# A change to a kernel

A Trainium2 kernel in Tile for eight cores. Each change is traced through the code before it is run; then its result is given, and at the end why.

## The inputs

From the reference program:

~~~python
D_MODEL = 1024
BATCH = 1
SEQ = 512
DEPTH = 2
GRID_W = 64
CTX_LEN = 256
EPS = 1e-6
D_BRANCH = D_MODEL // 2
N_BRANCH = 3
HEAD_DIM = 64
ATT_HEADS = D_BRANCH // HEAD_DIM
ATT_KV_HEADS = ATT_HEADS // 4
WINDOW = 128
ATT_BLOCK = 128
ROPE_BASE = 10000.0
HG_DK = 128
HG_HEADS = D_BRANCH // HG_DK
HG_DV = D_BRANCH // HG_HEADS
HG_CHUNK = 64
MLP_CHUNK = 128
MLP_GROUP_DIM = 128
MLP_GROUPS = D_BRANCH // MLP_GROUP_DIM
D_FF = -(-8 * D_MODEL // (3 * 256)) * 256
IN_SPLITS = (ATT_HEADS * HEAD_DIM, ATT_KV_HEADS * HEAD_DIM, ATT_KV_HEADS * HEAD_DIM,
             D_BRANCH, D_BRANCH, D_BRANCH, D_BRANCH, D_BRANCH,
             D_BRANCH, D_BRANCH, N_BRANCH * D_MODEL)
D_IN = sum(IN_SPLITS)
kernel_name = "hybrid_gated_parallel_dit_block"
_drawn_inputs = setup_float32
def setup_float32(seed: int = 0) -> dict:
    key = jax.random.key(0)
    ks = jax.random.split(key, 24)
    nrm = lambda k, shape, s: jax.random.normal(k, shape, jnp.float32) * s
    D = D_MODEL
    return {
        'x': nrm(ks[0], (BATCH, SEQ, D), 1.0),
        'c': nrm(ks[1], (BATCH, D), 1.0),
        'ctx': nrm(ks[2], (BATCH, CTX_LEN, D), 1.0),
        'c_ctx': nrm(ks[3], (D,), 1.0),
        'w_ada': nrm(ks[4], (DEPTH, D, 6 * D), 0.5 * D ** -0.5),
        'b_ada': nrm(ks[5], (DEPTH, 6 * D), 0.02),
        'norm1_g': 1.0 + nrm(ks[6], (DEPTH, D), 0.02),
        'norm2_g': 1.0 + nrm(ks[7], (DEPTH, D), 0.02),
        'w_in': nrm(ks[8], (DEPTH, D, D_IN), D ** -0.5),
        'attn_sink': nrm(ks[9], (DEPTH, ATT_HEADS), 1.0),
        'hg_lb_logits': nrm(ks[10], (DEPTH, 2, D_BRANCH), 1.0),
        'hg_norm_g': 1.0 + nrm(ks[11], (DEPTH, D_BRANCH), 0.02),
        'mlp_v_norm_g': 1.0 + nrm(ks[12], (DEPTH, D_BRANCH), 0.02),
        'mlp_v_norm_b': nrm(ks[13], (DEPTH, D_BRANCH), 0.02),
        'mlp_ws': nrm(ks[14], (DEPTH, MLP_GROUPS, MLP_CHUNK, MLP_CHUNK), MLP_CHUNK ** -0.5),
        'mlp_bs': 1.0 + nrm(ks[15], (DEPTH, MLP_GROUPS, MLP_CHUNK), 0.02),
        'w_branch': nrm(ks[16], (DEPTH, N_BRANCH, D_BRANCH, D), D_BRANCH ** -0.5),
        'w_out': nrm(ks[17], (DEPTH, D, D), D ** -0.5),
        'w_ffn_gate': nrm(ks[18], (DEPTH, D, D_FF), D ** -0.5),
        'w_ffn_up': nrm(ks[19], (DEPTH, D, D_FF), D ** -0.5),
        'w_ffn_down': nrm(ks[20], (DEPTH, D_FF, D), D_FF ** -0.5),
        'final_norm_g': 1.0 + nrm(ks[21], (D,), 0.02),
    }
def setup_float32(seed=0):
    import zlib
    import numpy as np
    out = dict(_drawn_inputs(seed))
    spreads = {}
    factors = {'ctx': 3.551,
     'norm1_g': 5.764,
     'norm2_g': 6.793,
     'attn_sink': 8.0,
     'hg_lb_logits': 8.0,
     'hg_norm_g': 8.0,
     'mlp_v_norm_g': 8.0,
     'mlp_v_norm_b': 8.0,
     'mlp_bs': 8.0,
     'final_norm_g': 2.743}
    for name, (base, spread) in spreads.items():
        noise = np.random.default_rng([zlib.crc32(name.encode()), seed]).standard_normal(out[name].shape)
        drawn = base * np.exp(spread * noise) if base else spread * noise
        out[name] = __import__('jax').numpy.asarray(drawn.astype(out[name].dtype))
    for name, factor in factors.items():
        out[name] = (out[name] * factor).astype(out[name].dtype)
    return out
def setup_inputs():
    return {k: jnp.asarray(v).astype(jnp.bfloat16) for k, v in setup_float32(0).items()}
~~~

## The kernel

This version passes the check below. Parts that the changes do not touch are left out, as marked.

~~~python
import numpy as np
import ml_dtypes
import concourse.bass as bass
from concourse import mybir
BF = mybir.dt.bfloat16
F32 = mybir.dt.float32
ALU = mybir.AluOpType
ACT = mybir.ActivationFunctionType
AX = mybir.AxisListType
G8 = [list(range(8))]
ALL = ("core_a", "core_b", "hbm")
EPS = 1e-6
# ... lines 13 to 26 left out
def _consts():
    i = np.arange(128)
    I, Pp = i[:, None], i[None, :]
# ... lines 30 to 49 left out
        lev.append(np.concatenate(blocks, axis=1))
        msk.append(np.concatenate(masks, axis=1))
# ... lines 52 to 66 left out
    ident = np.eye(128, dtype=np.float32)
# ... lines 68 to 70 left out
    misc = np.concatenate([sel, ident, mleft, mright], axis=1).astype(ml_dtypes.bfloat16)
# ... lines 72 to 83 left out
def kernel(tc, ins, outs):
# ... lines 85 to 97 left out
    with st:
        P1 = st.enter_context(tc.sbuf_pool(name="p1", bufs=1))
# ... lines 100 to 102 left out
        def bank(name, tag, dt=F32):
            return PS.tile([128, 512 if dt == F32 else 1024], dt, name=name, tag=tag, bufs=2)
        def bank2(name):
            return PS.tile([128, 2, 512], F32, name=name, tag="sp", bufs=1)
        def t1(shape, dt, name, **kw):
            return P1.tile(shape, dt, name=name, tag=name, **kw)
        def bc(ap, axis, shape):
            return ap.unsqueeze(axis).to_broadcast(shape)
# ... lines 111 to 114 left out
        mm = nc.tensor.matmul
        V = nc.vector
        A_ = nc.scalar
        def set_ln():
            A_.preload_act_table_set("natural_log_exp_and_others")
        def set_et():
            A_.preload_act_table_set("exp_and_others")
# ... lines 122 to 127 left out
        misc = t1([128, 640], BF, "misc")
        A_.dma_start(out=misc[:, 256:640], in_=misc_d[:, 256:640])
        A_.dma_start(out=vrow[0:8, :], in_=ins["c"][0].rearrange("(k p) -> k p", p=128))
        A_.dma_start(out=vrow[8:16, :], in_=ins["c_ctx"][:].rearrange("(k p) -> k p", p=128))
        A_.dma_start(out=vrow[16:18, :], in_=ins["b_ada"][0, bass.ds(pid * 256, 256)].rearrange("(k p) -> k p", p=128))
        A_.dma_start(out=vrow[18:34, :], in_=ins["norm1_g"][:].rearrange("l (k p) -> (l k) p", p=128))
        ident = misc[:, 256:384]
        mleft = misc[:, 384:512]
        mright = misc[:, 512:640]
        ADA = {"a": (0, 0, 2, "wbc", 16), "b": (0, 2048, 4, "SC", 66), "c": (1, 0, 6, "SA", 70)}
        wada = {}
        def load_ada(key, on=None):
            l, c0, nb, tg, _ = ADA[key]
# ... lines 141 to 145 left out
        brow = P1.tile([1, 772], BF, name="brow", tag="vn")
        wR = [None, None]
        wA = [None, None]
        wG = [None, None]
        def cols(l, dst, off, n, on=None):
            v = ins["w_in"][l].rearrange("(k p) n -> p k n", p=128)
            hold(nc.sync.dma_start(out=dst, in_=v[:, :, bass.ds(off, n)]), on)
        def load_winR(l, on=None):
# ... lines 154 to 159 left out
        def load_winV(l, on=None):
            cols(l, wR[l][:, :, 64:128], 3840 + pid * 64, 64, on)
            cols(l, wR[l][:, :, 0:64], 640 + d_kv * 64, 64, on)
        def load_winA(l, on=None):
# ... lines 164 to 172 left out
        def load_winG(l, on=None):
# ... lines 174 to 183 left out
        for (key, n) in (("mlp_bs", 128), ("mlp_v_norm_g", 64), ("mlp_v_norm_b", 64), ("hg_lb_logits", 128), ("attn_sink", 1)):
# ... lines 185 to 188 left out
        wsr = t1([128, 2, 128], BF, "wsr")
# ... lines 190 to 205 left out
            w = P1.tile([128, 8, 1024], BF, name=f"wo{l}", tag="SA")
# ... lines 207 to 225 left out
        ones1 = t1([1, 128], BF, "ones1")
# ... lines 227 to 234 left out
        SEG = [(0, 64, 0), (64, 96, 1)]
        xT = t1([128, 8, 96], F32, "xT")
        for h in range(2):
            pt = bank(f"xt{h}", "b1", BF)
# ... lines 239 to 242 left out
        def collect(groups, stream):
            sync = []
            for sends, acq in groups:
                sync += acq
            with tc.collective(replica_groups=G8, shared_outs=sync, sems=len(groups), stream=stream) as cc:
                tots = []
                for (sends, acq), rv in zip(groups, cc.sems):
                    tot = 0
                    for (o, i, mode) in sends:
                        if mode == "agk":
                            tot += cc.remote_dma_broadcast_einops(o, i, remote_sem=rv, repeat="R p k n -> S p k R n")
                        elif mode == "ag":
                            tot += cc.remote_dma_broadcast_einops(o, i, remote_sem=rv, repeat="R p f -> S p R f")
                        else:
                            tot += cc.remote_dma_broadcast_einops(o, i, remote_sem=rv, rearrange="R p S f -> S p R f")
                    tots.append(tot)
                for (sends, acq), rv, tot in zip(groups, cc.sems, tots):
                    cc.wait_inc(rv, tot, acquire=acq)
        adaS = [{}, {}]
        adav = {}
        def ada(key):
            l, c0, nb, _, bo_ = ADA[key]
            ps = bank(f"ada{key}", "pt")
            for i in range(nb):
                for k in range(8):
                    mm(ps[:, 2 * i:2 * i + 2], wada[key][:, k, i * 128:(i + 1) * 128], scT[:, k, :], start=(k == 0), stop=(k == 7))
            mine = P1.tile([128, 2 * nb], F32, name=f"adam{key}", tag=f"adam{key}")
            V.tensor_tensor(mine[:].rearrange("p (i w) -> p i w", w=2), ps[:, 0:2 * nb].rearrange("p (i w) -> p i w", w=2),
                            bc(vv(bo_, nb), 2, [128, nb, 2]), ALU.add)
            allv = P1.tile([128, 8, 2 * nb], F32, name=f"adaa{key}", tag=f"adaa{key}")
            collect([([(allv[:], mine[:], "ag")], [allv[:]])], "ada")
            adav[key] = allv[:].rearrange("p r (i w) -> p (r i) w", w=2).rearrange("p (v j) w -> p v j w", j=8)
        def ada_1(key):
            l = ADA[key][0]
            v = adav[key]
            A1 = P1.tile([128, 8, 2], F32, name=f"A1_{l}", tag=f"A1_{l}")
            V.scalar_tensor_tensor(A1[:], v[:, 1], 1.0, bc(n1g[l], 2, [128, 8, 2]), ALU.add, ALU.mult)
            adaS[l].update(A1=A1, B1=v[:, 0])
        def ada_2(key):
            l = ADA[key][0]
            v = adav[key]
            o = 0 if key == "b" else 2
            A2 = P1.tile([128, 8, 2], F32, name=f"A2_{l}", tag=f"A2_{l}")
            V.scalar_tensor_tensor(A2[:], v[:, o + 2], 1.0, bc(n2g[l], 2, [128, 8, 2]), ALU.add, ALU.mult)
            gg = P1.tile([128, 2, 8, 2], F32, name=f"gg_{l}", tag=f"gg_{l}")
            V.tensor_scalar(gg[:, 0], v[:, o], 0.5, None, ALU.mult)
            V.tensor_scalar(gg[:, 1], v[:, o + 3], 0.5, None, ALU.mult)
            adaS[l].update(A2=A2, B2=v[:, o + 1], g1=gg[:, 0], g2=gg[:, 1])
        def warm(n):
# ... lines 292 to 297 stand in the diff
            sq = P1.tile([128, 8, hi - lo], BF, name=f"sq{w}", tag=f"sq{w}")
            for h in range(2):
                A_.activation(sq[:, 4 * h:4 * h + 4], xT[:, 4 * h:4 * h + 4, lo:hi], ACT.Square)
            sqt[w] = sq
        def norm_rs(w):
            lo, hi, _ = SEG[w]
            n = hi - lo
            ps = bank("nps", "b1")
            for k in range(8):
                mm(ps[:, 0:n], onesD[:], sqt[w][:, k, :], start=(k == 0), stop=(k == 7))
            rs = P1.tile([128, n], F32, name=f"rs{w}", tag=f"rs{w}")
            rsqrt(rs[:], ps[:, 0:n])
            rst[w] = rs
        def norm_xa(w, A):
            lo, hi, _ = SEG[w]
            n = hi - lo
            xa = P1.tile([128, 8, n], F32, name=f"xa{w}", tag=f"xa{w}")
            V.tensor_tensor(xa[:], xT[:, :, lo:hi], bc(A[:, :, w], 2, [128, 8, n]), ALU.mult)
# ... lines 316 to 333 left out
        for w in range(2):
            lo, hi, _ = SEG[w]
# ... lines 336 to 338 left out
            V.tensor_tensor(hs[:], xT[:, :, lo:hi], bc(rst[w][:], 1, [128, 8, n]), ALU.mult)
            hraw.append(hs)
        vT = t1([128, 76], F32, "vT")
        pv = bank("pv", "pt", BF)
        nc.tensor.transpose(pv[:, 0:34], vrow[:], ident[0:34, 0:34])
# ... lines 344 to 349 left out
        cth = t1([128, 16], F32, "cth")
        A_.activation(cth[:], vv(0, 16), ACT.Exp, scale=-1.0)
        V.tensor_scalar(cth[:], cth[:], UMAX, 1.0, ALU.min, ALU.add)
        V.reciprocal(cth[:], cth[:])
# ... lines 354 to 360 stand in the diff
        hgh = t1([128, 2, 4], F32, "hgh")
        def late_vectors():
            pv = bank("pv", "pt", BF)
            nc.tensor.transpose(pv[:, 0:42], wrow[:], ident[0:42, 0:42])
            V.tensor_copy(vT[:, 34:76], pv[:, 0:42])
            V.tensor_scalar(hgh[:].rearrange("p l h -> p (l h)"), vv(50, 8), 0.5, None, ALU.mult)
        hT = [hx0, hc0]
        first = None
        def modulate(w, k, eng):
            h_ = hT[w]
            a_, b_ = adaS[0]["A1"][:, k, w:w + 1], adaS[0]["B1"][:, k, w:w + 1]
            if eng == "v":
                return V.tensor_scalar(h_[:, k, :], h_[:, k, :], a_, b_, ALU.mult, ALU.add)
            return A_.activation(h_[:, k, :], h_[:, k, :], ACT.Identity, scale=a_, bias=b_)
        for k in (0, 1, 2, 3, 4):
            first = modulate(0, k, "v")
        for k in (5, 6, 7):
            modulate(0, k, "a")
# ... lines 379 to 385 stand in the diff
                V.tensor_copy(bcs[:, o:o + n], pb[:, 0:n])
        bsb = [bcs[:, 0:128], bcs[:, 128:256]]
        vgb = [bcs[:, 256:320], bcs[:, 320:384]]
# ... lines 389 to 395 left out
        hold(nc.sync.dma_start(out=misc[:, 0:256], in_=misc_d[:, 0:256]), first)
# ... lines 397 to 412 left out
        def layer(l, hx, hc):
            need = l == 0
            S = adaS[l]
            W = 96 if need else 64
            LO = 0 if need else 2
            wr, wa = wR[l], wA[l]
            segs = SEG if need else SEG[:1]
            rv = P1.tile([128, 6, 256], BF, name="rv", tag="rv")
# ... lines 421 to 426 left out
            def lhs(tt, k):
                return hc[:, k, 128 * tt:128 * tt + 128] if tt < 2 else hx[:, k, 128 * (tt - 2):128 * (tt - 1)]
            def rowp(tt, tag):
                ps = bank("rowp", tag)
                for t in (tt, tt + 1):
                    o = (t - tt) * 256
                    for k in range(8):
                        i_ = mm(ps[:, o:o + 256], lhs(t, k), wr[:, k, 128:384], start=(k == 0), stop=(k == 7))
                        mark.setdefault("first", i_)
                        if tt < 2:
                            mark.setdefault("ctx", i_)
                pv_ = ps[:].rearrange("p (t n) -> p t n", t=2)
                A_.activation(u[:, tt:tt + 2, :], pv_[:, :, 128:256], ACT.Exp, scale=-1.0)
                V.tensor_copy(rv[:, tt:tt + 2, 128:256], pv_[:, :, 0:128])
            def rowv(a, b, tag):
                ps = bank("rowv", tag)
                for t in range(a, b):
# ... lines 444 to 451 stand in the diff
                if l == 1:
                    lu = P1.tile([128, 4, 128], F32, name="lu", tag="scr3", bufs=2)
# ... lines 454 to 471 stand in the diff
            rowp(2, "pa")
            if need:
                for k in (0, 1, 2, 3, 4):
                    modulate(1, k, "v")
                for k in (5, 6, 7):
                    modulate(1, k, "a")
# ... lines 478 to 498 stand in the diff
                load_br(1, mark["ctx"])
                load_wo(1, mark["ctx"])
                load_winG(1, mark["ctx"])
                load_brc(1, mark["ctx"])
            px = projx(wa, 0, "pa")
            xc = P1.tile([128, 512], BF, name="xc", tag="xc")
# ... lines 505 to 510 stand in the diff
                for tt in range(a, b):
                    nc.tensor.transpose(pk[:, (tt - a) * 128:(tt - a + 1) * 128], kr[:, tt, :], ident)
                A_.copy(kT[:, a * 128:b * 128], pk[:, 0:(b - a) * 128])
# ... lines 514 to 523 stand in the diff
            for tt in range(6):
                mm(pe_[:, 1, 256 + tt:257 + tt], nhi[:, tt, :], lev[:, 1152:1153], start=True, stop=True)
            ke = P1.tile([128, 6, 128], BF, name="ke", tag="ke")
            A_.activation(ke[:, 2:6, :], pe_[:, 0, :].rearrange("p (t n) -> p t n", t=4), ACT.Exp, scale=-1.0)
            A_.activation(ke[:, 0:2, :], pe_[:, 1, 0:256].rearrange("p (t n) -> p t n", t=2), ACT.Exp, scale=-1.0)
# ... lines 529 to 543 stand in the diff
            for dst, o, tg in ((aq, 0, "b1"), (ak, 128, "pa")):
                pr = bank("pr", tg)
                mm(pr[0:64, :], misc[:, o:o + 64], xc[:], start=True, stop=False)
                mm(pr[0:64, :], misc[:, o + 64:o + 128], xs[:], start=False, stop=True)
                A_.copy(dst[:], pr[0:64, :])
            pr = bank("pr", "pt")
            mm(pr[0:64, 0:256], misc[:, 128:192], qkc[:], start=True, stop=True)
            A_.copy(akc[:], pr[0:64, 0:256])
            ag_src = P1.tile([64, 8, 2, W], BF, name=f"ag_src{W}", tag="ag_src")
            c_src = P1.tile([128, 8, W], BF, name=f"c_src{W}", tag="c_src")
            o_src = P1.tile([128, 8, W], BF, name=f"o_src{W}", tag="o_src")
            g_src = P1.tile([128, 8, 3, W], BF, name=f"g_src{W}", tag="g_src")
            g_d = P1.tile([128, 8, 3, W], BF, name=f"g_d{W}", tag="g_d")
# ... lines 557 to 559 left out
            cuT = P1.tile([128, 768], BF, name="cuT", tag="cuT")
            tb = P1.tile([64, 768], F32, name="tb", tag="scr3", bufs=2)
            kvs = P1.tile([128, 6, 128], F32, name="kvs", tag="scr3", bufs=2)
            Sst = P1.tile([128, 6, 128], F32, name="Sst", tag="e1")
            Sin = P1.tile([128, 6, 128], BF, name="Sin", tag="Sin")
            GP = nc.gpsimd
            def states():
                for (a, b) in ((2, 6), (0, 2)):
# ... lines 568 to 574 stand in the diff
                    if i == 0:
                        V.memset(Sst[:, 0, :], 0.0)
                    if need or i >= 2:
                        GP.tensor_copy(Sin[:, bass.ds(ci, 1), :].rearrange("p a n -> p (a n)"), Sst[:, i, :])
                    if i < 5:
                        V.scalar_tensor_tensor(Sst[:, i + 1, :], Sst[:, i, :], Dt[:, bass.ds(ci, 1)],
                                               kvs[:, bass.ds(ci, 1), :].rearrange("p a n -> p (a n)"), ALU.mult, ALU.add)
            def f_bgcu(c):
                ps = projc(wa, 2, "b1") if c else projx(wa, 2, "b1")
# ... lines 584 to 591 stand in the diff
                A_.activation(g_src[:, :, b, lo:hi], ps[:, 0:n].rearrange("p (s w) -> p s w", s=8), ACT.Tanh, scale=0.5)
            def mlp_norm():
                sm = P1.tile([128, 6, 2], F32, name="sm", tag="sm")
                V.tensor_reduce(sm[:].rearrange("p t w -> p (t w)"), sta[:].rearrange("p r f -> p f r"), AX.X, ALU.add)
# ... lines 596 to 599 left out
                V.tensor_scalar(var[:], var[:], 0.0, EPS, ALU.max, ALU.add)
                nc.gpsimd.tensor_tensor(var[:], var[:], nhalf[:].to_broadcast([128, 6]), ALU.pow)
                mark["sm"], mark["var"] = sm, var
            def mlp_norm2():
                sm, var = mark["sm"], mark["var"]
                vn = P1.tile([128, 6, 64], F32, name="vn", tag="vn")
                V.tensor_tensor(vn[:], cvv, bc(sm[:, :, 0], 2, [128, 6, 64]), ALU.subtract)
                vb = P1.tile([128, 6, 64], BF, name="vb", tag="vb")
                V.tensor_tensor(vb[:], vn[:], bc(var[:], 2, [128, 6, 64]), ALU.mult)
                mark["vn"] = vb
            def mlp_norm3():
                vn = mark["vn"]
                V.tensor_tensor(vn[:], vn[:], bc(vgb[l], 1, [128, 6, 64]), ALU.mult)
                vnb = P1.tile([128, 6, 64], BF, name="vnb", tag="vnb")
                V.tensor_tensor(vnb[:], vn[:], bc(vbb[l], 1, [128, 6, 64]), ALU.add)
                mark["vnb"] = vnb
            def mlp_out():
                vnb = mark["vnb"]
                for (a, b, lo, hi) in ((2, 6, 0, 64), (0, 2, 64, 96)) if need else ((2, 6, 0, 64),):
# ... lines 619 to 635 stand in the diff
                qc = qT[:, tt * 128:(tt + 1) * 128]
                kc = kT[:, tt * 128:(tt + 1) * 128]
                for h in range(2):
                    pa = bank("parg", "pa")
                    mark["args"] = mm(pa[:], nhi[:, tt, :], lev[:, 512 * h:512 * h + 512], start=True, stop=True)
# ... lines 641 to 647 stand in the diff
                qc = qT[:, tt * 128:(tt + 1) * 128]
                kc = kT[:, tt * 128:(tt + 1) * 128]
                att = P2.tile([128, 8, 128], BF, name="att", tag="att")
                for h in range(2):
                    pt = bank("patt", "pt")
                    for a in range(4 * h, 4 * h + 4):
                        mm(pt[:, (a % 4) * 128:(a % 4 + 1) * 128], EK[:, a, :] if a < 7 else kc, EQ[:, a, :] if a < 7 else qc,
# ... lines 655 to 663 stand in the diff
                if tt < 2:
                    A_.activation(o_src[:, 4 * tt:4 * tt + 4, 64:96], po[:, 0:128].rearrange("p (s w) -> p s w", s=4), ACT.Copy, scale=QS)
                else:
                    A_.activation(o_src[:, 2 * (tt - 2):2 * (tt - 2) + 2, 0:64], po[:, 0:128].rearrange("p (s w) -> p s w", s=2), ACT.Copy, scale=QS)
            Pms, PTs = {}, {}
            def locs_of(qi):
                j = qi - 2
                return [t for t in (j - 1, j, j + 1) if 0 <= t < 4] if qi >= 2 else []
            def at_score(qi):
                j = qi - 2
                locs = locs_of(qi)
                qa = aq[:, j * 128:(j + 1) * 128] if qi >= 2 else qkc[0:64, qi * 128:(qi + 1) * 128]
                nk = len(locs) + 2
                sp = bank2("sp")
                sf = sp[:].rearrange("p a n -> p (a n)")
                if locs:
# ... lines 680 to 682 left out
                    mm(sf[:, 0:nl_], qa, ak[:, locs[0] * 128:locs[0] * 128 + nl_], start=True, stop=not (ml or mr), skip_group_check=True)
                    if ml:
                        mm(sf[:, 0:128], ident, mleft, start=False, stop=not mr, skip_group_check=True)
# ... lines 686 to 688 left out
                for u_ in range(2):
                    mm(sf[:, c0 + 128 * u_:c0 + 128 * u_ + 128], qa, akc[:, 128 * u_:128 * u_ + 128], start=True, stop=True)
                nkk = nk * 128
                mm(sf[:, nkk:nkk + 1], ones1[:], sink8[:, l:l + 1], start=True, stop=True)
                mx = P2.tile([128, 1], F32, name="mx", tag="mx")
                V.tensor_reduce(mx[:], sf[:, 0:nkk + 1], AX.X, ALU.max)
# ... lines 695 to 698 left out
                A_.activation(Pm[:, 0:nkk + 1], sf[:, 0:nkk + 1], ACT.Exp, bias=nb[:], scale=0.125, accum_out=den[:])
                Pms[qi] = (Pm, den, nkk)
            def at_norm(qi):
                Pm, den, nkk = Pms[qi]
                V.reciprocal(den[:], den[:])
                V.tensor_scalar(Pm[:, 0:nkk], Pm[:, 0:nkk], den[:], None, ALU.mult)
                Pms[qi] = Pm
            def at_tr(qi):
                nk = len(locs_of(qi)) + 2
                pp = bank("pp", "b1", BF)
                for a in range(nk):
                    nc.tensor.transpose(pp[:, a * 128:(a + 1) * 128], Pms[qi][:, a * 128:(a + 1) * 128], ident)
# ... lines 711 to 798 stand in the diff
            orr = P1.tile([128, 4, W], F32, name=f"orr{W}", tag="kT")
            bT = P1.tile([128, 4, W], BF, name=f"bT{W}", tag="xs")
            mT = P1.tile([128, 8, W], BF, name=f"mT{W}", tag="qT")
            odv = o_d[:].rearrange("p (h e) w -> p h e w", e=2)
            gdv = g_d[:].rearrange("p r b w -> p (r b) w").rearrange("p (b j) w -> p b j w", b=3)
            bgh = P1.tile([128, 4, W], F32, name=f"bgh{W}", tag="scr3", bufs=2)
            def ro_pre(w):
                lo, hi, _ = SEG[w]
                n = hi - lo
                V.tensor_tensor(bgh[:, :, lo:hi], ag_d[:].rearrange("p r b w -> p r b w")[:, 1:9:2, 1, lo:hi],
                                bc(hgh[:, l, :], 2, [128, 4, n]), ALU.mult)
            def ro_sum(w):
                lo, hi, _ = SEG[w]
                V.tensor_tensor(os_[:, :, lo:hi], odv[:, :, 0, lo:hi], odv[:, :, 1, lo:hi], ALU.add)
                V.tensor_tensor(osq[:, :, lo:hi], os_[:, :, lo:hi], os_[:, :, lo:hi], ALU.mult)
                V.tensor_tensor(os_[:, :, lo:hi], os_[:, :, lo:hi], bgh[:, :, lo:hi], ALU.mult)
            def ro_rs(w):
                lo, hi, _ = SEG[w]
                n = hi - lo
                ph = bank("ph", "b1")
                phv = ph[:, 0:4 * n].rearrange("p (h w) -> p h w", h=4)
                for h in range(4):
                    mm(phv[:, h], onesH[:], osq[:, h, lo:hi], start=True, stop=True)
                A_.activation(orr[:, :, lo:hi], phv, ACT.Ln, bias=epsT[:])
                A_.activation(orr[:, :, lo:hi], orr[:, :, lo:hi], ACT.Exp, scale=-0.5)
            def ro_b(w):
                lo, hi, _ = SEG[w]
                V.tensor_tensor(bT[:, :, lo:hi], os_[:, :, lo:hi], orr[:, :, lo:hi], ALU.mult)
            gms = {}
            def mg_ac(w, j0, jn, tag):
                lo, hi, _ = SEG[w]
# ... lines 830 to 840 left out
                def evac():
                    V.scalar_tensor_tensor(gm[:, 0, j0:j0 + jn], gdv[:, 0, j0:j0 + jn, lo:hi], 1.0, pyv[:, 0], ALU.add, ALU.mult)
                    V.scalar_tensor_tensor(gm[:, 1, j0:j0 + jn], gdv[:, 2, j0:j0 + jn, lo:hi], 1.0, pyv[:, 1], ALU.add, ALU.mult)
                    V.tensor_tensor(gm[:, 0, j0:j0 + jn], gm[:, 0, j0:j0 + jn], gm[:, 1, j0:j0 + jn], ALU.add)
                return evac
            def mg_b(w, tags):
                lo, hi, _ = SEG[w]
# ... lines 848 to 859 left out
            def resid(w, views, g):
                lo, hi, _ = SEG[w]
                n = hi - lo
                for (j0, jn, pv_) in views:
                    tmp = P1.tile([128, 8, n], F32, name=f"rt{w}", tag="scr3", bufs=2)
                    V.tensor_tensor(tmp[:, j0:j0 + jn], pv_, bc(g[:, j0:j0 + jn, w], 2, [128, jn, n]), ALU.mult)
                    V.tensor_tensor(xT[:, j0:j0 + jn, lo:hi], xT[:, j0:j0 + jn, lo:hi], tmp[:, j0:j0 + jn], ALU.add)
            def outp(w, nk, pick, g, tags, mid=None):
                lo, hi, _ = SEG[w]
                n = hi - lo
                jn = 8 // len(tags)
                for t_, tg in enumerate(tags):
                    p1_ = bank("pwo", tg)
                    v_ = p1_[:, 0:jn * n].rearrange("p (j w) -> p j w", j=jn)
                    for j in range(t_ * jn, t_ * jn + jn):
# ... lines 875 to 877 left out
                        if mid is not None and j == 1:
                            mid()
                    resid(w, [(t_ * jn, jn, v_)], g)
            def outp_parts(w, parts, pick, g, tags):
                n = SEG[w][1] - SEG[w][0]
                jn = 8 // len(tags)
                vs = [bank("pwo", tg)[:, 0:jn * n].rearrange("p (j w) -> p j w", j=jn) for tg in tags]
                for pi, (a, b) in enumerate(parts):
                    for t_ in range(len(tags)):
                        for j in range(t_ * jn, t_ * jn + jn):
                            for k in range(a, b):
                                lw, rh = pick(j, k)
                                mm(vs[t_][:, j - t_ * jn], lw, rh, start=(pi == 0 and j == t_ * jn and k == a),
# ... lines 891 to 893 left out
            def wout(w):
                lo, hi, _ = SEG[w]
                outp(w, 8, lambda j, k: (wo[l][:, k, j * 128:(j + 1) * 128], mT[:, k, lo:hi]), S["g1"], (("pt", "pt"), ("b1",))[w])
            ev0 = mg_ac(0, 0, 4, "pt")
            for w in range(len(segs)):
                ro_pre(w)
# ... lines 900 to 916 stand in the diff
            if need:
                mg_b(1, ("b1",))
            xa = norm_xa(0, S["A2"])
# ... lines 920 to 922 left out
            if need:
                wout(1)
                norm_sq(1)
# ... lines 926 to 932 stand in the diff
            for (lo, hi, w) in segs:
                n = hi - lo
                N = 8 * n
# ... lines 936 to 939 left out
                for i in range(3):
                    M = 128 if i < 2 else 96
                    pg = bank("pg", "pa")
                    pu = bank("pu", "pt")
                    for (pp_, gu) in ((pg, 0), (pu, 1)):
                        for k in range(8):
                            i_ = mm(pp_[0:M, 0:N], wg[l][:, k, gu, i * 128:i * 128 + M], hsrc[:, k, :], start=(k == 0), stop=(k == 7))
                            if ffirst is None and (gu == 1 or not need):
# ... lines 948 to 950 left out
                    th = P2.tile([128, 512], F32, name="th", tag="E")
                    A_.activation(th[0:M, 0:N], pg[0:M, 0:N], ACT.Tanh, scale=0.5)
                    V.scalar_tensor_tensor(th[0:M, 0:N], th[0:M, 0:N], 1.0, pg[0:M, 0:N], ALU.add, ALU.mult)
# ... lines 954 to 966 left out
            set_ln()
            def down(w, mid=None):
# ... lines 969 to 972 left out
                outp(w, 24, pick, S["g2"], (("b1", "b1"), ("pa", "pt"))[w], mid) if need else outp_parts(w, ((0, 16), (16, 24)), pick, S["g2"], ("b1", "b1"))
            down(0)
            if not need:
# ... lines 976 to 980 left out
            def mid():
                norm_rs(0)
                res.append(norm_send(0, xa, S1["B1"]))
            down(1, mid)
            hx = res[0]
            norm_sq(1)
# ... lines 987 to 992 stand in the diff
        norm_sq(0)
        xa = P1.tile([128, 8, 64], F32, name="xa0", tag="xa0")
        V.tensor_tensor(xa[:], xT[:, :, 0:64], bc(fng, 2, [128, 8, 64]), ALU.mult)
# ... lines 996 to 998 left out
        for h in range(2):
            V.tensor_tensor(fo[:, 4 * h:4 * h + 4], xa[:, 4 * h:4 * h + 4], bc(rst[0][:], 1, [128, 4, 64]), ALU.mult)
            pf = bank("pf", "b1", BF)
            for k in range(4):
                nc.tensor.transpose(pf[0:64, k * 128:(k + 1) * 128], fo[:, 4 * h + k, :], ident)
            fr = P1.tile([64, 512], BF, name=f"fr{h}", tag=("xc", "xs")[h])
            if h == 0:
                A_.copy(fr[:], pf[0:64, 0:512])
# ... lines 1007 to 1009 left out
            groups.append(([(fa[:], fr[:], "ag")], [fa[:]], fa))
        collect([g_[0:2] for g_ in groups], "main")
        for h in range(2):
            (nc.sync, nc.scalar)[h].dma_start(out=outs[0][0].rearrange("(r p) n -> p r n", r=8)[:, :, 512 * h:512 * h + 512], in_=groups[h][2][:])
~~~

## The check

Each version is built for the chip and then run in the instruction-level simulator with its race detector on. The run must end, and the outputs must be finite and agree with the reference within bounds. A version can fail by a data race, a semaphore race, a deadlock, NaN or inf, wrong values, a read of memory that it has not written, or a refusal by the build. The simulator fills memory that was never written with NaN and refuses most reads of bytes that still belong to an earlier tile. Tile gives a tile its slot at its first write; tiles of one tag take their slots in the order in which the code first writes them, while other ready work may be reordered; a deadlock over slots is found when the kernel is built.

## Change 1, to the kernel above

~~~diff
--- before.py
+++ after.py
@@ -292,6 +292,10 @@
             pz = bank("pz", "b1")
             for _ in range(n):
                 mm(pz[:], ident, lev[:, 0:512], start=True, stop=True)
+        def warm0(n):
+            pz = bank("pz", "b1")
+            for _ in range(n):
+                mm(pz[:, 0:384], ident, misc[:, 256:640], start=True, stop=True)
         sqt, rst = {}, {}
         def norm_sq(w):
             lo, hi, _ = SEG[w]
@@ -354,7 +358,9 @@
         scT = t1([128, 8, 2], BF, "scT")
         V.tensor_tensor(scT[:].rearrange("p k w -> p w k"), cth[:].rearrange("p (w k) -> p w k", w=2),
                         vv(0, 16).rearrange("p (w k) -> p w k", w=2), ALU.mult)
+        warm0(8)
         ada("a")
+        warm0(13)
         hx0 = gather(0, hraw[0])
         hc0 = gather(1, hraw[1])
         ada_1("a")
@@ -379,7 +385,6 @@
         bcs = t1([128, 768], BF, "bcs")
         sink8 = t1([1, 2], BF, "sink8")
         def row_consts():
-            V.tensor_scalar(sink8[:], brow[0:1, 768:770], 8.0, None, ALU.mult)
             for (o, n) in ((0, 512), (512, 256)):
                 pb = bank("pbc", "b1")
                 mm(pb[:, 0:n], ones1[:], brow[0:1, o:o + n], start=True, stop=True)
@@ -444,8 +449,8 @@
                     o = (t - a) * 128
                     for k in range(8):
                         mm(ps[:, o:o + 128], lhs(t, k), wr[:, k, 0:128], start=(k == 0), stop=(k == 7))
-                V.tensor_copy(rv[:, a:b, 0:128], ps[:, 0:(b - a) * 128].rearrange("p (t n) -> p t n", n=128))
-            def fgate(a, b):
+                return lambda: V.tensor_copy(rv[:, a:b, 0:128], ps[:, 0:(b - a) * 128].rearrange("p (t n) -> p t n", n=128))
+            def fgate(a, b, hook=None):
                 n = b - a
                 V.tensor_scalar(u[:, a:b], u[:, a:b], UMAX, None, ALU.min)
                 A_.activation(nl[:, a:b], u[:, a:b], ACT.Ln, bias=1.0)
@@ -454,18 +459,22 @@
                     V.tensor_tensor(lu[:, 0:n], u[:, a:b], bc(lbv[:], 1, [128, n, 128]), ALU.mult)
                 A_.activation(e1[:, a:b], nl[:, a:b], ACT.Exp, scale=-1.0)
                 if l == 1:
+                    if hook is not None:
+                        hook()
                     A_.activation(lu[:, 0:n], lu[:, 0:n], ACT.Ln, bias=1.0)
                     V.tensor_tensor(nl[:, a:b], nl[:, a:b], lu[:, 0:n], ALU.subtract)
                     V.tensor_tensor(e1[:, a:b], e1[:, a:b], bc(olb[:], 1, [128, n, 128]), ALU.mult)
                 V.tensor_copy(nhi[:, a:b], nl[:, a:b])
+                if hook is not None and l == 0:
+                    hook()
                 V.tensor_tensor(kr[:, a:b], u[:, a:b], e1[:, a:b], ALU.mult)
             def projx(w_, ct, tag):
-                px = bank("px", tag)
+                px = bank("px", tag) if isinstance(tag, str) else tag
                 for k in range(8):
                     mm(px[:], w_[:, k, ct * 128:(ct + 1) * 128], hx[:, k, :], start=(k == 0), stop=(k == 7))
                 return px
             def projc(w_, ct, tag):
-                pc = bank("pc", tag)
+                pc = bank("pc", tag) if isinstance(tag, str) else tag
                 for k in range(8):
                     mm(pc[:, 0:256], w_[:, k, ct * 128:(ct + 1) * 128], hc[:, k, :], start=(k == 0), stop=(k == 7))
                 return pc
@@ -478,21 +487,26 @@
             rowp(4, "pt")
             fgate(2, 6)
             rowp(0, "pa")
-            fgate(0, 2)
-            set_et()
             qT = P1.tile([128, 768], BF, name="qT", tag="qT")
             tq = P1.tile([128, 768], F32, name="tq", tag="scr3", bufs=2)
-            def qsilu(ps, a, b):
-                A_.activation(tq[:, a:b], ps[:, 0:b - a], ACT.Tanh, scale=0.5)
-                V.scalar_tensor_tensor(qT[:, a:b], tq[:, a:b], 1.0, ps[:, 0:b - a], ALU.add, ALU.mult)
-            qsilu(projx(wa, 1, "b1"), 256, 768)
-            rowv(2, 6, "pt")
-            if need:
-                qsilu(projc(wa, 1, "b1"), 0, 256)
-            rowv(0, 2, "pt")
-            if need:
-                row_consts()
-                late_vectors()
+            qp = bank2("qp")
+            projx(wa, 1, qp[:, 0, :])
+            ev_va = rowv(2, 6, "pt")
+            if need:
+                projc(wa, 1, qp[:, 1, :])
+            ev_vb = rowv(0, 2, "pt")
+            if need:
+                V.tensor_scalar(sink8[:], brow[0:1, 768:770], 8.0, None, ALU.mult)
+            fgate(0, 2, ev_va)
+            ev_vb()
+            set_et()
+            def qtanh(a, b, h):
+                A_.activation(tq[:, a:b], qp[:, h, 0:b - a], ACT.Tanh, scale=0.5)
+            def qmul(a, b, h):
+                V.scalar_tensor_tensor(qT[:, a:b], tq[:, a:b], 1.0, qp[:, h, 0:b - a], ALU.add, ALU.mult)
+            qtanh(256, 768, 0)
+            if need:
+                qtanh(0, 256, 1)
             if need:
                 load_winR(1, None)
             else:
@@ -505,6 +519,9 @@
             xs = P1.tile([128, 512], BF, name="xs", tag="xs")
             V.tensor_tensor(xc[:], px[:], cs[:, 0:512], ALU.mult)
             V.tensor_tensor(xs[:], px[:], cs[:, 512:1024], ALU.mult)
+            qmul(256, 768, 0)
+            if need:
+                qmul(0, 256, 1)
             kT = P1.tile([128, 768], BF, name="kT", tag="kT")
             for (a, b) in ((2, 6), (0, 2)) if need else ((2, 6),):
                 pk = bank("pk", "b1", BF)
@@ -514,10 +531,6 @@
             pc = projc(wa, 0, "pt")
             qkc = P1.tile([128, 256], BF, name="qkc", tag="qkc")
             A_.copy(qkc[:], pc[:, 0:256])
-            pw = bank("pw", "b1", BF)
-            nc.tensor.transpose(pw[:, 0:128], wsr[:, l, :], ident)
-            wsT = P1.tile([128, 128], BF, name="wsT", tag="wsT")
-            V.tensor_copy(wsT[:], pw[:, 0:128])
             pe_ = bank2("pend")
             mm(pe_[:, 0, :], lev[:, 1024:1152], nhi[:, 2:6, :], start=True, stop=True)
             mm(pe_[:, 1, 0:256], lev[:, 1024:1152], nhi[:, 0:2, :], start=True, stop=True)
@@ -529,15 +542,6 @@
             Dt = P1.tile([128, 6], F32, name="Dt", tag="Dt")
             A_.activation(Dt[:], pe_[:, 1, 256:262], ACT.Exp, scale=-1.0)
             V.tensor_tensor(ke[:], ke[:], kr[:], ALU.mult)
-            stt = P1.tile([128, 12], F32, name="stt", tag="stt")
-            sv = stt[:].rearrange("p (t w) -> p t w", w=2)
-            cvv = rv[:, :, 64:128]
-            V.tensor_reduce(sv[:, :, 0], cvv, AX.X, ALU.add)
-            sta = P1.tile([128, 8, 12], F32, name="sta", tag="sta")
-            sqf = P1.tile([128, 6, 64], F32, name="sqf", tag="scr3", bufs=2)
-            V.tensor_tensor(sqf[:], cvv, cvv, ALU.mult)
-            V.tensor_reduce(sv[:, :, 1], sqf[:], AX.X, ALU.add)
-            collect([([(sta[:], stt[:], "ag")], [sta[:]])], "stat")
             aq = P1.tile([64, 512], BF, name="aq", tag="aq")
             ak = P1.tile([64, 512], BF, name="ak", tag="ak")
             akc = P1.tile([64, 256], BF, name="akc", tag="akc")
@@ -568,7 +572,7 @@
                     kvp = bank("kvp", "pt")
                     for tt in range(a, b):
                         mm(kvp[:, (tt - a) * 128:(tt - a + 1) * 128], ke[:, tt, :], rv[:, tt, 128:256], start=True, stop=True)
-                    V.tensor_copy(kvs[:, a:b, :], kvp[:, 0:(b - a) * 128].rearrange("p (t n) -> p t n", n=128))
+                    A_.copy(kvs[:, a:b, :], kvp[:, 0:(b - a) * 128].rearrange("p (t n) -> p t n", n=128))
             def states_rec():
                 for i in range(6):
                     ci = vslot[i]
@@ -584,8 +588,8 @@
                 n, t0, lo, hi = (256, 0, 64, 96) if c else (512, 256, 0, 64)
                 A_.copy(cuT[64:128, t0:t0 + n], ps[64:128, 0:n])
                 A_.activation(tb[:, t0:t0 + n], ps[0:64, 0:n], ACT.Tanh, scale=0.5)
-                V.scalar_tensor_tensor(ag_src[:, :, 1, lo:hi], tb[:, t0:t0 + n].rearrange("p (s w) -> p s w", s=8), 1.0,
-                                       ps[0:64, 0:n].rearrange("p (s w) -> p s w", s=8), ALU.add, ALU.mult)
+                post.append(lambda: V.scalar_tensor_tensor(ag_src[:, :, 1, lo:hi], tb[:, t0:t0 + n].rearrange("p (s w) -> p s w", s=8), 1.0,
+                                                           ps[0:64, 0:n].rearrange("p (s w) -> p s w", s=8), ALU.add, ALU.mult))
             def f_gate(b, c):
                 ps = projc(wG[l], b, "b1") if c else projx(wG[l], b, "b1")
                 n, lo, hi = (256, 64, 96) if c else (512, 0, 64)
@@ -619,17 +623,14 @@
                     n = b - a
                     pm = bank("pm", "pt")
                     for tt in range(a, b):
-                        mm(pm[64:128, (tt - a) * 128:(tt - a + 1) * 128], vnb[:, tt, :], wsT[:], start=True, stop=True)
-                    def evac(a=a, b=b, lo=lo, hi=hi, n=n, pm=pm):
-                        mt = P1.tile([128, 4, 128], BF, name="mt", tag="mt")
-                        V.tensor_tensor(mt[64:128, 0:n, :], pm[64:128, 0:n * 128].rearrange("p (t n) -> p t n", n=128),
-                                        bc(bsb[l][64:128], 1, [64, n, 128]), ALU.add)
-                        V.tensor_tensor(c_src[64:128, :, lo:hi], mt[64:128, 0:n, :].rearrange("p t (s w) -> p (t s) w", w=hi - lo),
-                                        cuT[64:128, a * 128:b * 128].rearrange("p (s w) -> p s w", s=8), ALU.mult)
-                    post.append(evac)
+                        mm(pm[64:128, (tt - a) * 128:(tt - a + 1) * 128], vnb[:, tt, :], wsT[:], start=True, stop=False)
+                        mm(pm[64:128, (tt - a) * 128:(tt - a + 1) * 128], ones1[:, 0:64], bsb[l][0:1], start=False, stop=True)
+                    post.append(lambda a=a, b=b, lo=lo, hi=hi, n=n, pm=pm: V.tensor_tensor(
+                        c_src[64:128, :, lo:hi], pm[64:128, 0:n * 128].rearrange("p (s w) -> p s w", s=8),
+                        cuT[64:128, a * 128:b * 128].rearrange("p (s w) -> p s w", s=8), ALU.mult))
             post = []
             Es, EQs, EKs, atts = {}, {}, {}, {}
-            def hg_args(tt, kv_eng):
+            def hg_args(tt):
                 E = P2.tile([128, 8, 128], BF, name="E", tag="E")
                 EQ = P2.tile([128, 8, 128], BF, name="EQ", tag="EQ")
                 EK = P2.tile([128, 7, 128], BF, name="EK", tag="EK")
@@ -641,7 +642,7 @@
                     A_.activation(E[:, 4 * h:4 * h + 4].rearrange("p a n -> p (a n)"), pa[:], ACT.Exp, scale=-1.0)
                     V.tensor_tensor(EQ[:, 4 * h:4 * h + 4], E[:, 4 * h:4 * h + 4], bc(qc, 1, [128, 4, 128]), ALU.mult)
                     m = 4 - h
-                    kv_eng.tensor_tensor(EK[:, 4 * h:4 * h + m], E[:, 4 * h:4 * h + m], bc(kc, 1, [128, m, 128]), ALU.mult)
+                    V.tensor_tensor(EK[:, 4 * h:4 * h + m], E[:, 4 * h:4 * h + m], bc(kc, 1, [128, m, 128]), ALU.mult)
                 EQs[tt], EKs[tt] = EQ, EK
             def hg_att(tt):
                 EQ, EK = EQs[tt], EKs[tt]
@@ -655,9 +656,14 @@
                            start=True, stop=True)
                     V.tensor_tensor(att[:, 4 * h:4 * h + 4].rearrange("p a n -> p (a n)"), pt[:], msk[:, 512 * h:512 * h + 512], ALU.mult)
                 atts[tt] = att
-            def hg_out(tt):
+            obk = {}
+            def obank(key):
+                if key not in obk:
+                    obk[key] = bank("po", "b1")
+                return obk[key]
+            def hg_out(tt, key):
                 att, EQ = atts[tt], EQs[tt]
-                po = bank("po", "b1")
+                po = obank(key)
                 for a in range(8):
                     mm(po[:, 0:128], rv[:, tt, 128:256], att[:, a, :], start=(a == 0), stop=False)
                 mm(po[:, 0:128], Sin[:, tt, :], EQ[:, 7, :], start=False, stop=True)
@@ -711,88 +717,101 @@
                 PT = P2.tile([128, 640], BF, name="PT", tag="PT")
                 A_.copy(PT[:, 0:nk * 128], pp[:, 0:nk * 128])
                 PTs[qi] = PT
-            def at_out(qi):
+            def at_out(qi, key):
                 j = qi - 2
                 tiles = [t + 2 for t in locs_of(qi)] + [0, 1]
                 nk = len(tiles)
-                po = bank("pao", "b1")
+                po = obank(key)
                 for a, t in enumerate(tiles):
-                    mm(po[0:64, 0:128], rv[:, t, 0:64], PTs[qi][:, a * 128:(a + 1) * 128], start=(a == 0), stop=(a == nk - 1))
+                    mm(po[0:64, 128:256], rv[:, t, 0:64], PTs[qi][:, a * 128:(a + 1) * 128], start=(a == 0), stop=(a == nk - 1))
                 if qi < 2:
-                    A_.copy(ag_src[:, 4 * qi:4 * qi + 4, 0, 64:96], po[0:64, 0:128].rearrange("p (s w) -> p s w", s=4))
+                    A_.copy(ag_src[:, 4 * qi:4 * qi + 4, 0, 64:96], po[0:64, 128:256].rearrange("p (s w) -> p s w", s=4))
                 else:
-                    A_.copy(ag_src[:, 2 * j:2 * j + 2, 0, 0:64], po[0:64, 0:128].rearrange("p (s w) -> p s w", s=2))
-            if need:
-                F1 = {0: lambda: f_bgcu(0), 1: lambda: f_gate(0, 0), 2: lambda: f_gate(1, 0), 3: lambda: f_gate(2, 0), 4: lambda: f_gate(0, 1)}
-                F2 = {0: lambda: f_bgcu(1), 1: lambda: (ada("b"), ada("c")), 3: mlp_out, 4: lambda: f_gate(1, 1)}
+                    A_.copy(ag_src[:, 2 * j:2 * j + 2, 0, 0:64], po[0:64, 128:256].rearrange("p (s w) -> p s w", s=2))
+            if need:
+                F1 = {0: lambda: f_bgcu(0), 1: lambda: f_gate(0, 0), 2: lambda: f_gate(1, 0), 3: lambda: f_gate(2, 0), 4: lambda: f_gate(0, 1),
+                      5: lambda: (f_gate(1, 1), f_gate(2, 1))}
+                F2 = {0: lambda: f_bgcu(1), 1: lambda: (late_vectors(), ada("b"), ada("c"), row_consts())}
                 order = (2, 3, 4, 5, 0, 1)
-                nrm = 0
             else:
-                F1 = {0: lambda: f_bgcu(0), 1: lambda: f_gate(0, 0), 2: lambda: f_gate(1, 0)}
-                F2 = {2: mlp_out}
+                F1 = {0: lambda: f_bgcu(0), 1: lambda: f_gate(0, 0), 2: lambda: f_gate(1, 0), 3: lambda: f_gate(2, 0)}
+                F2 = {}
                 order = (2, 3, 4, 5)
-                nrm = 0
             at_score(order[0])
-            hg_args(order[0], V)
+            at_norm(order[0])
+            hg_args(order[0])
             states()
-            at_norm(order[0])
-            states_rec()
+            pw = bank("pw", "b1", BF)
+            nc.tensor.transpose(pw[:, 0:128], wsr[:, l, :], ident)
+            wsT = P1.tile([128, 128], BF, name="wsT", tag="wsT")
+            V.tensor_copy(wsT[:], pw[:, 0:128])
+            stt = P1.tile([128, 12], F32, name="stt", tag="stt")
+            sv = stt[:].rearrange("p (t w) -> p t w", w=2)
+            cvv = rv[:, :, 64:128]
+            V.tensor_reduce(sv[:, :, 0], cvv, AX.X, ALU.add)
+            sta = P1.tile([128, 8, 12], F32, name="sta", tag="sta")
+            sqf = P1.tile([128, 6, 64], F32, name="sqf", tag="scr3", bufs=2)
+            V.tensor_tensor(sqf[:], cvv, cvv, ALU.mult)
+            V.tensor_reduce(sv[:, :, 1], sqf[:], AX.X, ALU.add)
+            collect([([(sta[:], stt[:], "ag")], [sta[:]])], "stat")
             if need:
                 load_wg(0, mark["args"])
                 load_br(0, mark["args"])
                 load_brc(0, mark["args"])
             for i, tt in enumerate(order):
                 last = i == len(order) - 1
-                for p_ in post:
-                    p_()
-                post.clear()
                 if i == 1 and not need:
                     load_wg(1, mark["args"])
                 if i == 2:
                     load_wd(l, 0, mark["args"])
-                if i in F1:
-                    F1[i]()
+                F1[i]()
+                hg_att(tt)
                 at_tr(tt)
-                if not last:
+                if last:
+                    set_ln()
+                else:
                     at_score(order[i + 1])
-                if i > 0:
-                    hg_out(order[i - 1])
-                hg_att(tt)
-                if not last:
+                if i == 3:
+                    mlp_out()
+                for p_ in post:
+                    p_()
+                post.clear()
+                if i == 1:
+                    hg_out(order[0], "h0")
+                if last:
+                    at_out(tt, i)
+                    hg_out(tt, i)
+                else:
+                    if i > 0:
+                        hg_out(tt, i)
                     at_norm(order[i + 1])
-                    hg_args(order[i + 1], GP)
-                at_out(tt)
-                if i == nrm:
+                    hg_args(order[i + 1])
+                    at_out(tt, i)
+                if i == 0:
+                    states_rec()
+                if i == 1:
                     mlp_norm()
-                if i == nrm + 1:
+                if i == 2:
                     mlp_norm2()
-                if i == nrm + (2 if need else 1):
                     mlp_norm3()
                 if i in F2:
                     F2[i]()
+                for p_ in post:
+                    p_()
+                post.clear()
                 if need and i == 4:
                     ada_2("b")
-            if need:
-                f_gate(2, 1)
-                hg_out(order[-1])
-            else:
-                px = bank("px", "b1")
-                for k in range(8):
-                    mm(px[:], wG[l][:, k, 256:384], hx[:, k, :], start=(k == 0), stop=(k == 7))
-                    if k == 4:
-                        hg_out(order[-1])
-                A_.activation(g_src[:, :, 2, 0:64], px[:].rearrange("p (s w) -> p s w", s=8), ACT.Tanh, scale=0.5)
-            set_ln()
+            warm(4)
             if need:
                 load_wo(0, mark["first"])
                 load_winA(1, None)
             collect([
+                ([(g_d[:].rearrange("p r b w -> p r (b w)"), g_src[:].rearrange("p r b w -> p r (b w)"), "a2a")], [g_d[:]]),
                 ([(ag_d[0:64, 1:9].rearrange("p r b w -> p r (b w)"), ag_src[:].rearrange("p r b w -> p r (b w)"), "a2a"),
                   (ag_d[64:128, 0:8].rearrange("p r b w -> p r (b w)"), ag_src[:].rearrange("p r b w -> p r (b w)"), "a2a"),
                   (c_d[0:64, 1:9], c_src[64:128], "a2a"),
                   (c_d[64:128, 0:8], c_src[64:128], "a2a")], [ag_d[:], c_d[:]]),
                 ([(o_d[:], o_src[:], "a2a")], [o_d[:]]),
-                ([(g_d[:].rearrange("p r b w -> p r (b w)"), g_src[:].rearrange("p r b w -> p r (b w)"), "a2a")], [g_d[:]]),
             ], "main")
             os_ = P1.tile([128, 4, W], F32, name=f"os{W}", tag="kr")
             osq = P1.tile([128, 4, W], BF, name=f"osq{W}", tag="xc")
@@ -900,17 +919,16 @@
             ro_sum(0)
             ro_rs(0)
             ev1 = mg_ac(0, 4, 4, "pt")
-            if need:
-                ro_sum(1)
-                ro_rs(1)
+            ev0()
             ro_b(0)
             ev2 = mg_ac(1, 0, 8, "pa") if need else None
-            ev0()
             ev1()
+            if need:
+                ro_sum(1)
             mg_b(0, ("pa", "b1"))
             if need:
+                ro_rs(1)
                 ro_b(1)
-            if need:
                 ev2()
             wout(0)
             norm_sq(0)
@@ -926,7 +944,7 @@
                 xa = norm_xa(1, S["A2"])
                 norm_rs(1)
                 hc2 = norm_send(1, xa, S["B2"])
-            warm(4 if need else 11)
+            warm(4 if need else 22)
             set_et()
             fds = []
             ffirst = None
@@ -987,6 +1005,7 @@
             xa = norm_xa(1, S1["A1"])
             norm_rs(1)
             hc = norm_send(1, xa, S1["B1"])
+            warm(3)
             return hx, hc
         hx, hc = layer(0, *hT)
         layer(1, hx, hc)
~~~

### Trace

**Step 1, inventory in diff order.**
- `warm0` is added: dummy matmuls into a "b1" bank from `misc[:, 256:640]`, called around `ada("a")`.
- The `sink8` scaling leaves `row_consts`.
- `rowv` returns its copy as a lambda; `fgate` takes a `hook`; `projx`/`projc` accept an AP.
- q projections go to `qp = bank2("qp")` (tag "sp"); tanh and multiply are split, with `qmul` after `xc`/`xs`.
- `wsT`, `stt`, `sqf` and the "stat" collect move after `states()`. The `kvs` copy goes to ScalarE.
- `f_bgcu` defers one op to `post`. `mlp_out` adds the bias by a K=1 matmul, and `mt` goes.
- EK moves from GpSimd to VectorE. `obank` shares a "b1" bank between `hg_out` (columns 0:128) and `at_out` (128:256).
- The block loop is reordered; `late_vectors` and `row_consts` move to `F2[1]`; `set_ln` moves into the last trip.
- The main collect's groups are permuted, the tail `ro_*`/`ev*` calls reordered, and warm counts changed.

**Step 2, warm0.** Does it read unwritten bytes? `A_.dma_start(out=misc[:, 256:640], ...)` stands earlier, and 256:640 is exactly the 384 columns read. The later DMA writes 0:256 only. The output is 384 fp32 = 1536 bytes, inside one bank. `pz` is never read, so it frees after its matmuls.

**Step 3, the qp bank.** Tag "sp" has bufs=1. First-write order is `qp`, `pend`, `sp`. `pend` must wait for `qp`'s last readers, the `qmul` calls, which come before `pe_ = bank2("pend")`. `qmul` needs only `tq` and `qp`. `qp[:, 0, :]` and `qp[:, 1, :]` are separate 2 KiB banks, and each projection's group closes before the next opens. In layer 1 only half 0 is written and read, since `need` guards the other. No cycle.

**Step 4, delayed rowv evacuations.** "pt" has two slots. `rowp(4, "pt")` is evacuated by an Exp and a copy, then the two `rowv` tiles take both. The next "pt" user is `projc(wa, 0, "pt")`, after `fgate(0, 2, ev_va)` and `ev_vb()`. Is the hook called in both layers? Layer 1 calls it after the `e1` Exp, layer 0 after `nhi`, and `fgate(2, 6)` passes none. Each evacuation runs once, before `cvv` or `rv[:, t, 0:64]` is read.

**Step 5, scr3 (two slots).** First-write order is now `tq`, `kvs`, `sqf`, `tb`, then `bgh`. `kvs` lives until `states_rec()` at the end of trip 0, yet `tb` is written in `F1[0]` before that. Does `tb` starve? `tq` is dead after `qmul`, so `kvs` and `sqf` hold the two slots. `sqf` dies at its `tensor_reduce`, which needs neither `tb` nor `states_rec`; `tb` takes that slot from the free pool. Even if it took the slot of `kvs`, `states_rec` depends only on `kvs`, `Dt` and `Sst`, none of which needs `tb`. No cycle either way.

**Step 6, constants moved late.** `brow` has tag "vn". Its last printed read is `row_consts` in trip 1, and `vn` is first written by `mlp_norm2` in trip 2, so the order holds. `sink8` is written before `fgate(0, 2)`, hence before `at_score`. `vgb`/`vbb` are read by `mlp_norm3` in trip 2, `bsb` by `mlp_out` in trip 3: both after trip 1. `late_vectors()` precedes `ada("b")`, whose `vv(66, ...)` needs `vT[:, 34:76]`; `ada("c")` with `vv(70, ...)` follows. `hgh` is read only in `ro_pre`. The lines computing `lbv` are left out; its printed use is in layer 1.

**Step 7, bias matmul.** Stationary `ones1[:, 0:64]` is [1, 64], moving `bsb[l][0:1]` is [1, 128], output is 64 partitions by 128 columns: legal. The value at (m, n) is `bsb[n]`, as the former broadcast add gave. Could the next tile's start=True slip in before this tile's bias matmul? The Trainium skill's PSUM page says such a start clears the bits of the bank in the written quadrants. `vnb` already depends on `vgb`/`vbb`, from the same first 512-column copy as `bsb`, so the bias operands are ready earlier, and same-bank TensorE writes keep queue order. Layout: x gives 512/8 = 64 columns, context 256/8 = 32; both equal `hi - lo`. Two "pm" banks fill "pt", and the `post` flush directly behind frees them.

**Step 8, shared po bank.** Trip 0: `at_out(2, 0)` alone. Trip 1: `hg_out(2, "h0")` gets its own bank, then `hg_out(3, 1)` and `at_out(3, 1)` share one. Trip 5: `at_out`, then `hg_out`. `at_out`'s start=True clears bits in quadrants 0 and 1; would that break a `hg_out` group still waiting for `Sin`? Both write the same tile's bank on TensorE in queue order, so the nine `hg_out` matmuls are issued first, and the Trainium skill's TensorE page says matmuls complete in program order. ScalarE's read of 0:128 against the matmul into 128:256 is a two-engine same-bank pair within one tensor, which Tile serializes.

"b1" occupancy, trip 0: `f_bgcu` tile and `pp`; then `po` waits for the `post` lambda, flushed before `at_out`. Trip 1: gate, `pp`, "h0", key 1, each evacuated in turn.

**Step 9, P2 lifetimes.** `att(3)` is now written before `hg_out(2)` reads `att(2)`, so with two slots that write need not wait. The P2 line is left out, but the earlier code wrote `EQ(i+1)` before `hg_out(i)` read `EQ(i)` without a bufs override, so the pool likely has at least two. `EQ(4)` follows `hg_out(2)`: two suffice.

**Step 10, loop tables and collects.** `F1` has keys 0–5 or 0–3, matching `order`. `mlp_norm` in trip 1 reads `sta`, collected before the loop. Group permutation keeps each semaphore paired with its total through `zip`. After `set_ln` in the last trip only copies follow in the loop; the last tanh, in `F1`, is before it.

**Step 11, tail.** `ev0` and `ev1` both precede `mg_b(0, ...)`; `ev2` precedes `mg_b(1, ...)`. Banks: "pt" two, "pa" `ev2` plus `mg_b`'s, which fill its two slots; each drain reads no later bank. `ro_sum(1)` precedes `ro_rs(1)` and `ro_b(1)`. EK on VectorE has legal SBUF operands.

**Step 12, weighing.** No fault follows from the printed lines. The riskiest access is the shared `po` bank, closed by queue order on one tile and by Tile's same-bank serialization; next is `tb` against `kvs`, closed by `sqf`'s early release. The version is expected to pass.

Verdict before the run: it passes the check (chance of passing: 82 in 100).

### Result

The version passed the check.

## Why change 1 passed

A near version deadlocked:

~~~text
concourse.bass_interp.DeadlockException: Deadlock detected!
Tile wo0_1209 (needed by I-1210, InstDMACopy from kernel.py::209) is waiting for a slot of tag 'SA' of pool 'p1' (bufs=1); all of that tag's slots are held by wadac_307.
Tile px_703 (needed by I-704, InstMatmult from kernel.py::474) is waiting for a slot of tag 'b1' of pool 'ps' (bufs=2); all of that tag's slots are held by pc_692, po_674.
If the tiles on a line above must be live at the same time, raise bufs= for their tag or give some of them another tag.
Core 0, ins I-705, InstMatmult from kernel.py::474 deadlocked waiting for instruction I-704, InstMatmult from kernel.py::474 to start in instruction I-705
[cut]
~~~

From that version to this one:

~~~diff
--- before.py
+++ after.py
@@ -732,5 +732,5 @@
                 F1 = {0: lambda: f_bgcu(0), 1: lambda: f_gate(0, 0), 2: lambda: f_gate(1, 0), 3: lambda: f_gate(2, 0), 4: lambda: f_gate(0, 1),
                       5: lambda: (f_gate(1, 1), f_gate(2, 1))}
-                F2 = {0: lambda: f_bgcu(1), 1: lambda: (ada("b"), ada("c"), row_consts(), late_vectors())}
+                F2 = {0: lambda: f_bgcu(1), 1: lambda: (late_vectors(), ada("b"), ada("c"), row_consts())}
                 order = (2, 3, 4, 5, 0, 1)
             else:
@@ -778,5 +778,5 @@
                 post.clear()
                 if i == 1:
-                    hg_out(order[0], 0)
+                    hg_out(order[0], "h0")
                 if last:
                     at_out(tt, i)
@@ -797,4 +797,7 @@
                 if i in F2:
                     F2[i]()
+                for p_ in post:
+                    p_()
+                post.clear()
                 if need and i == 4:
                     ada_2("b")
~~~

The tightest place is the two "b1" slots at the turn from the first to the second trip.

`F2[0]` is `f_bgcu(1)`. It takes a "b1" bank through `projc(wa, 2, "b1")`, and its last reader is the op deferred to `post`. In the near version nothing flushed `post` after `F2[i]()`. That version also called `hg_out(order[0], 0)` in trip 1, which kept the bank that `at_out` had opened under key 0.

The message names both holders: `pc_692` and `po_674` fill "b1" while `px_703` waits. Likely that px is `f_gate(0, 0)`, called by `F1[1]()` ahead of the ops that release either bank. The rule is in the message: a tile waits while all slots of its tag are held.

The passing version cuts both holds. The second `for p_ in post:` loop runs right after `F2[i]()`, and the key "h0" lets the first `po` end at `at_out`. Either edit alone appears enough for this px; not run.

`wo0_1209` waiting on `wadac_307` is likely downstream: `ada("c")`, which reads `wada["c"]`, stands in `F2[1]`, after the blocked px.

The near version also put `late_vectors()` after `ada("b")`, which takes `vv(66, ...)` from columns that `late_vectors` fills. Its message does not show that fault.

On a chip. No chip run of this version is shown, and a pass in the simulator leaves that open.

The trace in hindsight. The deciding step was 8, but only in part. It saw that "h0" gets its own bank, without saying that key 0 would hold a slot across the trip.

Step 8 is false in "then `po` waits for the `post` lambda": `A_.copy(PT[:, 0:nk * 128], pp[:, 0:nk * 128])` also frees a slot, that of `pp`. Its trip 0 list, "`f_bgcu` tile and `pp`; then `po`", omits the bank of `f_bgcu(1)`, one of the two holders in the message, and the flush after `F2[i]()` is never examined. Its trip 1 list omits the two `pbc` tiles of `row_consts`.

Step 5's list "`tq`, `kvs`, `sqf`, `tb`, then `bgh`" leaves out layer 1's `lu`. Its "No cycle either way" rests on data dependences alone, which is not enough: in the near version the deferred op on `pc_692` needed nothing from `px_703` either, yet its release stood later in the code and the build deadlocked. Only the early release of `sqf` supports that step.

Step 6 rightly caught the `late_vectors` order. Step 9 inferred the left-out pool line; the pass agrees.

To carry over. When a PSUM bank's last read is deferred to a list, or one bank gets two users in different loop trips, list the holders of that tag at each trip boundary and, where `tc.manual_schedule` fixes the engines' order as here, check that the next tile of the tag does not find all its slots held by tiles whose releases stand later in the code.
